# A change to a kernel

A Trainium2 kernel in Tile. Each change is traced through the code before it is run; then its result is given, and at the end why.

## The inputs

From the reference program:

~~~python
D_MODEL = 1024
BATCH = 1
SEQ = 1024
DEPTH = 1
N_MEM = 256
EPS = 1e-6
MIX_WIDTH = D_MODEL
M_HEADS = 4
M_WIDTH = MIX_WIDTH // 2
M_DV = M_WIDTH // M_HEADS
M_DK = M_DV // 2
CONV_K = 4
CHUNK = 64
F_BIAS_LO = 3.0
F_BIAS_HI = 6.0
A_HEADS = 4
A_DV = 128
A_WIDTH = A_HEADS * A_DV
Q_LORA = 256
KV_LORA = 128
NOPE_DIM = 128
ROPE_DIM = 64
A_QK = NOPE_DIM + ROPE_DIM
ROPE_THETA = 10000.0
Q_BLOCK = 128
IN_SPLITS = (M_WIDTH, M_WIDTH, M_WIDTH, M_HEADS, M_HEADS, Q_LORA, KV_LORA, ROPE_DIM)
IN_COLS = sum(IN_SPLITS)
X_HEADS = 4
X_HD = 128
X_WIDTH = X_HEADS * X_HD
D_FF = 4 * D_MODEL
kernel_name = "hybrid_mlstm_mla_memxattn_block"
~~~

The reference program's inputs, by name, type and shape:

~~~text
x: float32 [1, 1024, 1024]
mem: float32 [1, 256, 1024]
positions: int32 [1, 1024]
norm_mix_g: float32 [1, 1024]
w_in: float32 [1, 1024, 1992]
conv_w: float32 [1, 4, 512]
conv_b: float32 [1, 512]
wq_m: float32 [1, 4, 128, 64]
wk_m: float32 [1, 4, 128, 64]
b_igate: float32 [1, 4]
b_fgate: float32 [1, 4]
m_out_g: float32 [1, 4, 128]
cq_norm_g: float32 [1, 256]
ckv_norm_g: float32 [1, 128]
w_uq: float32 [1, 256, 768]
w_ukv: float32 [1, 128, 1024]
qk_norm_q: float32 [1, 192]
qk_norm_k: float32 [1, 192]
a_out_g: float32 [1, 4, 128]
w_out: float32 [1, 1024, 1024]
norm_x_g: float32 [1, 1024]
norm_mem_g: float32 [1, 1024]
wq_x: float32 [1, 1024, 512]
wkv_x: float32 [1, 1024, 1024]
xq_norm_g: float32 [1, 128]
xk_norm_g: float32 [1, 128]
wo_x: float32 [1, 512, 1024]
norm_ffn_g: float32 [1, 1024]
w_ff1: float32 [1, 1024, 4096]
w_ff2: float32 [1, 4096, 1024]
~~~

## The kernel

This version passes the check below. Parts that the changes do not touch are left out, as marked.

~~~python
from contextlib import ExitStack
import concourse.bass as bass
import concourse.tile as tile
from concourse import mybir
from concourse.masks import make_identity
F32 = mybir.dt.float32
F32R = mybir.dt.float32r
BF16 = mybir.dt.bfloat16
I32 = mybir.dt.int32
AF = mybir.ActivationFunctionType
ALU = mybir.AluOpType
AX = mybir.AxisListType
PSUM = bass.MemoryType.PSUM
DRAM = bass.MemoryType.DRAM
EPS = 1e-6
P = 128
NK = 8
HT = 512
NEG = -1.0e30
PASSES = ((0, 0), (0, 1), (1, 0))
VEC = {}
_o = 0
# ... lines 23 to 26 left out
NVEC = _o
ROW = {"bg": (0, 8), "qr": (8, 72), "kr": (72, 136), "inv": (136, 168)}
NROW = 168
class Engine:
    def __init__(self, eng, log, fixed, per):
        self.eng, self.log, self.fixed, self.per = eng, log, fixed, per
    def __getattr__(self, name):
        f = getattr(self.eng, name)
        def call(*args, **kw):
            out = args[0] if args else kw["out"]
            n = 1
            for d in out.shape[1:]:
                n *= d
            if name == "tensor_reduce":
                n = 1
                for d in args[1].shape[1:]:
                    n *= d
            if self.per:
                self.log.append((self.eng, self.fixed + n * self.per))
            return f(*args, **kw)
        return call
class Weaver:
    def __init__(self, cap, lim, log):
        self.done, self.queue, self.active, self.now, self.n = {}, [], [], 0.0, 0
        self.free, self.lim, self.count, self.log, self.clock = dict(cap), lim, {}, log, {}
        self.hop, self.fready = 0.1, 0.0
    def settle(self, cost, final=False):
        self.now += cost
        t = self.now + self.hop
        for e, d in self.log:
            t = self.clock[e] = max(self.clock.get(e, 0.0), t) + d
            t += self.hop
        self.log.clear()
        return t
    def add(self, name, gen, need=(), prio=0, res=None):
        kind = name.rstrip("0123456789_")
        self.n += 1
        self.queue.append(dict(prio=(prio, self.n), name=name, kind=kind, gen=gen, need=tuple(need),
                               res=res or {}, ready=self.settle(0.0)))
    def take(self, **kw):
        for k, n in kw.items():
            self.free[k] -= n
            assert self.free[k] >= 0, (k, n)
    def give(self, **kw):
        for k, n in kw.items():
            self.free[k] += n
    def fits(self, res):
        return all(self.free[k] >= n for k, n in res.items())
    def pick(self, by):
        best = None
        for t in self.active + self.queue:
            if "on" not in t:
                if self.count.get(t["kind"], 0) >= self.lim.get(t["kind"], 1):
                    continue
                if any(n not in self.done for n in t["need"]):
                    continue
                t["ready"] = max([t["ready"]] + [self.done[n] for n in t["need"]])
            if not self.fits(t["res"]):
                continue
            late = max(0.0, t["ready"] - self.now)
            if late > 0 and t["ready"] >= by:
                continue
            key = (late, t["prio"])
            if best is None or key < best[0]:
                best = (key, t)
        return best and best[1]
    def step(self, by=1e9):
        t = self.pick(by)
        if t is None:
            return None
        if "on" not in t:
            t["on"] = True
            self.queue.remove(t)
            self.active.append(t)
            self.count[t["kind"]] = self.count.get(t["kind"], 0) + 1
        self.now = max(self.now, t["ready"])
        try:
            self.settle(0.0)
            c, t["res"], *free = next(t["gen"])
            t["last"] = max(t.get("last", 0.0), self.settle(c))
            t["ready"] = self.now if free and free[0] else t["last"]
            return c
        except StopIteration:
# ... lines 110 to 114 left out
    def until(self, cond):
        ok = (lambda: self.fits(cond)) if isinstance(cond, dict) else (lambda: all(n in self.done for n in cond))
        while not ok():
            assert self.step() is not None, (cond, self.free, [t["name"] for t in self.queue],
                                             [(t["name"], t["res"]) for t in self.active])
    def weave(self, fill, ratio, stop=None):
        credit = 0.0
        for c in fill:
            if c is stop:
                return
            if isinstance(c, tuple):
                ratio = c[0]
                continue
            if not isinstance(c, float):
                self.until(c)
                continue
            self.settle(c)
            credit = min(credit + c / ratio, self.cap)
            while credit > 0 or self.fready > self.now:
                d = self.step(self.fready)
                if d is None:
                    break
                credit -= d
            self.now = max(self.now, self.fready)
class Group:
    def __init__(self, w, c0, cols, act, evac, fm, nk=NK, gain=None, nblk=4, need=None, mkact=None, res=None, mark=None, pre=None, ratio=None):
        self.w, self.c0, self.cols, self.act, self.evac, self.fm = w, c0, cols, act, evac, fm
        self.nk, self.gain, self.nblk, self.need, self.mkact, self.res, self.mark, self.pre, self.ratio = (
            nk, gain, nblk, need, mkact, res, mark, pre, ratio)
class Trunk:
    def __init__(self, ctx, tc, a, out):
        self.ctx, self.tc, self.a, self.out = ctx, tc, a, out
        self.nc = tc.nc
        self.S = self.nc.sync
        self.log = []
        self.V = Engine(self.nc.vector, self.log, 0.065, 1 / 960)
        self.A = Engine(self.nc.scalar, self.log, 0.05, 1 / 1200)
        self.G = Engine(self.nc.gpsimd, self.log, 0.17, 0.17)
        self.T = Engine(self.nc.tensor, self.log, 0.0, 0.0)
    def split(self, hi, lo, src, gain=None):
        if gain is None:
            self.A.copy(hi, src)
            self.V.tensor_tensor(lo, src, hi.bitcast(F32), ALU.subtract)
        else:
            self.A.activation(hi, src, AF.Copy, scale=gain)
            self.V.scalar_tensor_tensor(lo, src, gain, hi.bitcast(F32), ALU.mult, ALU.subtract)
    def prefer(self, n, extra=0.0):
        end = []
        for e in (self.V, self.A):
            t = max(self.wv.clock.get(e.eng, 0.0), self.wv.now)
            for o, d in self.log:
                t += d if o is e.eng else 0.0
            end.append(t + e.fixed + n * e.per)
        return end[0] <= end[1] + extra + self.bias
    def copy(self, dst, src, scale=None):
# ... lines 170 to 172 left out
        if self.prefer(n):
            if scale is None:
                return self.V.tensor_copy(dst, src)
            else:
                return self.V.tensor_scalar(dst, src, scale, None, ALU.mult)
        elif scale is None:
            return self.A.copy(dst, src)
        else:
            return self.A.activation(dst, src, AF.Copy, scale=scale)
    bias = 0.29
    def vec(self, name, i):
        o = VEC[name][0] + i
        return self.vecs[:, o:o + 1]
    def raw(self, shape, name="raw"):
        return self.wp.tile(shape, F32, tag="raw", name=name, bufs=self.raw_bufs)
    def wu(self, shape, dt=F32R, name="wu"):
        return self.wp.tile(shape, dt, tag="wu", name=name, bufs=self.wu_bufs)
    def mp(self, shape=(P, HT), name="m"):
        return self.pm.tile(list(shape), F32, tag="m", name=name)
    def products(self, groups):
        T, ahead, near = self.T, self.ahead, self.near
        steps = [(g, k) for g in groups for k in range(g.nk)]
        loaded, units, ready = {}, {}, {}
        banks = [0.0] * 4
        nl = ns = 0
        ps = None
        for n, (g, k) in enumerate(steps):
            while nl < len(steps) and nl <= n + ahead:
                gg, kk = steps[nl]
                if gg.mkact is not None:
                    if gg.need is not None and nl > n:
                        if any(x not in self.wv.done for x in gg.need):
                            break
                    gg.mkact(kk, True)
                raw = self.raw([P, gg.cols])
                self.S.dma_start(raw, gg.w[kk * P:(kk + 1) * P, gg.c0:gg.c0 + gg.cols])
                loaded[nl] = raw
                nl += 1
            while ns < nl and ns <= n + near:
                gg, kk = steps[ns]
                if gg.mkact is not None:
                    gg.mkact(kk, False)
                u = self.wu([P, 2, gg.cols])
                self.split(u[:, 0], u[:, 1], loaded.pop(ns), None if gg.gain is None else self.vec(gg.gain, kk))
                ready[ns] = self.wv.settle(0.0)
                units[ns] = u
                ns += 1
            if k == 0:
                if g.mark is not None:
                    yield g.mark
                if g.ratio is not None:
                    yield (g.ratio,)
                if g.pre is not None:
                    yield from g.pre()
                if g.need is not None:
                    yield g.need
                ps = [self.pg.tile([P, HT], F32, tag="g", name="g") for _ in range(g.nblk)]
            u = units.pop(n)
            for j in range(g.nblk):
                for i, (x, y) in enumerate(PASSES):
                    st, sp = (k == 0 and i == 0), (k == g.nk - 1 and i == 2)
                    if g.fm:
                        T.matmul(ps[j], lhsT=u[:, x, j * P:(j + 1) * P], rhs=g.act[k][:, y, :], start=st, stop=sp)
                    else:
                        T.matmul(ps[j][:, :g.cols], lhsT=g.act[k][:, x, j * P:(j + 1) * P], rhs=u[:, y, :],
                                 start=st, stop=sp)
                self.wv.fready = 0.0
                if j == g.nblk - 1:
                    self.wv.fready = ready.get(n + 1, 0.0)
                elif k == 0:
                    self.wv.fready = banks[j + 1]
                yield 0.65
            if k == g.nk - 1:
                for j in range(g.nblk):
                    if g.res:
                        yield g.res
                    self.wv.settle(0.0)
                    g.evac(j, ps[j])
                    banks[j] = self.wv.settle(0.0)
                yield 0.0
    def stats_add(self, st, piece, first):
        if first:
            self.A.activation(st, piece, AF.Square)
        else:
            t = self.scr.tile([P, HT], F32, tag="sq", name="sq", bufs=1)
            self.A.activation(t, piece, AF.Square)
            self.V.tensor_tensor(st, st, t, ALU.add)
    def stats_cols(self, st, v, rstd):
        ps = self.mp((P, 4), "vps")
        for b in range(4):
            self.T.matmul(ps[:, b:b + 1], lhsT=st[:, b * P:(b + 1) * P], rhs=self.ones[:, 0:1],
                          start=True, stop=True)
        self.V.tensor_scalar(v, ps, 1.0 / 1024, EPS, ALU.mult, ALU.add)
        if rstd is not None:
            self.pow_(rstd, v)
    def pow_(self, out, v):
        n = v.shape[-1]
        self.G.tensor_tensor(out, v, self.m05[:, :n], ALU.pow)
    def pin(self, ins):
        self.tc.keep_in_program_order(ins)
    def diag4(self, dg, col4):
        for b in range(4):
            self.V.tensor_scalar_mul(dg[:, b * P:(b + 1) * P], self.ident, col4[:, b:b + 1])
    def spread(self, dst, dg):
        ps = self.mp(name="bps")
        self.T.matmul(ps, lhsT=self.ones, rhs=dg, start=True, stop=True)
        self.copy(dst, ps)
    def run(self):
        tc, nc, ctx = self.tc, self.nc, self.ctx
        V, A, G, T, S = self.V, self.A, self.G, self.T, self.S
        self.raw_bufs, self.wu_bufs = self.rb, self.wb
        self.cp = ctx.enter_context(tc.tile_pool(name="cp", bufs=1))
        rctx = ctx.enter_context(ExitStack())
        self.wp = rctx.enter_context(tc.tile_pool(name="wp", bufs=2, side="right"))
        self.ap = rctx.enter_context(tc.tile_pool(name="ap", bufs=8, side="right"))
        self.scr = rctx.enter_context(tc.tile_pool(name="scr", bufs=2, side="right"))
        self.pg = ctx.enter_context(tc.tile_pool(name="pg", bufs=4, space=PSUM))
        self.pm = ctx.enter_context(tc.tile_pool(name="pm", bufs=4, space=PSUM))
        self.dp = ctx.enter_context(tc.tile_pool(name="dp", bufs=1, space=DRAM))
        cp = self.cp
        self.vecs = cp.tile([P, NVEC], F32, tag="vecs", name="vecs")
        S.dma_start(self.vecs, self.a["vecs"])
        self.xgain = cp.tile([P, 1], F32, tag="xgain", name="xgain")
        V.tensor_scalar(self.xgain, self.vec("xqg", 0), self.vec("xkg", 0), 128.0 ** -0.5, ALU.mult, ALU.mult)
        gy = self.vecs[:, VEC["gy"][0]:VEC["gy"][0] + 4]
        V.tensor_scalar_mul(gy, gy, 0.5)
        self.ones = cp.tile([P, P], F32, tag="ones", name="ones")
        self.nc.gpsimd.memset(self.ones, 1.0)
        self.m05 = cp.tile([P, 16], F32, tag="m05", name="m05")
        self.nc.gpsimd.memset(self.m05, -0.5)
        self.ident = cp.tile([P, P], F32, tag="ident", name="ident")
        make_identity(nc, self.ident)
        warm = cp.tile([P, 1], F32, tag="warm", name="warm")
        A.activation(warm, self.ones[:, 0:1], AF.Sin)
        self.v0 = [cp.tile([P, 4], F32, tag=f"v0_{h}", name="v0") for h in range(2)]
        self.r0 = [cp.tile([P, 4], F32, tag=f"r0_{h}", name="r0") for h in range(2)]
        self.v1 = [cp.tile([P, 4], F32, tag=f"v1_{h}", name="v1") for h in range(2)]
        self.x1d = self.dp.tile([NK, P, HT], F32, tag="x1d", name="x1d")
        self.yd = self.dp.tile([8, 2, P, HT], F32, tag="yd", name="yd")
# ... lines 312 to 318 left out
        self.rd = self.dp.tile([2, 4, 4, P], F32, tag="rd", name="rd")
        self.kmd = self.dp.tile([2, P, HT], F32, tag="kmd", name="kmd")
        self.vmd = self.dp.tile([2, P, HT], F32, tag="vmd", name="vmd")
        qps = [None] * 4
        with ExitStack() as mctx:
            self.mx = self.jp = mctx.enter_context(tc.tile_pool(name="mx", bufs=1, reuse_waits="tile"))
            groups = (self.w_in(0) + self.w_in(1) + self.mem_kv() + self.w_out(0)
                      + [self.q_group(0, lambda j, ps: qps.__setitem__(j, ps))])
            groups[self.cut].mark = "attention"
            for g, r in zip(groups, self.ratio):
                g.ratio = r
            fill = self.products(groups)
            with ExitStack() as actx:
                self.mm = actx.enter_context(tc.tile_pool(name="mm", bufs=1, reuse_waits="tile"))
# ... lines 333 to 337 left out
            with ExitStack() as actx:
                self.mm = actx.enter_context(tc.tile_pool(name="mb", bufs=1, reuse_waits="tile"))
                assert wv.free["s2"] == self.s2
                wv.free["s2"] = self.s2 = self.s2b
                self.attention()
                wv.weave(fill, self.ratio[self.cut])
                wv.until(["fin%d" % b for b in range(8)])
        with ExitStack() as lctx:
            pool = lambda c, n, **kw: c.enter_context(tc.tile_pool(name=n, bufs=1, reuse_waits="tile", **kw))
# ... lines 347 to 352 left out
            self.x2d = self.dp.tile([2, NK, P, HT], F32, tag="x2d", name="x2d")
            self.hd = [self.dp.tile([16, P, HT], F32, tag=f"hd{i}", name="hd") for i in range(7)]
# ... lines 355 to 366 left out
    def big(self, tag, name, dt=F32, shape=(P, 2, HT)):
        pool = {"M": "accp", "W": "accp", "x0": "xb1", "x1": "xb2"}.get(tag, "ffa")
        return getattr(self, pool).tile(list(shape), dt, tag=tag, name=name, bufs=self.bufs[tag])
    bufs = dict(M=2, W=6, x0=8, x1=20, u=4, raw=3, L=4, L2=3)
    ratio = (1.416, 1.465, 1.465, 1.465, 1.465, 0.678, 1.0, 1.0, 0.5, 0.5, 1.186, 0.61, 0.915)
# ... lines 372 to 382 left out
    def mixer_consts(self):
        nc, mx, V, A, G, S = self.nc, self.mx, self.V, self.A, self.G, self.S
        self.rowp = mx.tile([P, NROW], F32, tag="rowp", name="rowp")
        S.dma_start(self.rowp, self.a["rows"].to_broadcast([P, NROW]))
        self.wqk = self.mm.tile([P, 4, P], F32, tag="wqk", name="wqk")
        S.dma_start(self.wqk, self.a["wqk"])
        self.identb = mx.tile([P, P], BF16, tag="identb", name="identb")
        V.tensor_copy(self.identb, self.ident)
        self.mask1 = mx.tile([P, P], BF16, tag="mask1", name="mask1")
# ... lines 392 to 394 left out
        self.pmk = self.mm.tile([4, 2, 2, 64], F32, tag="pmk", name="pmk")
        V.tensor_copy(self.pmk.rearrange("a p e m -> a (p e) m"),
                      self.ident[0:4, 0:4].unsqueeze(2).broadcast_to([4, 4, 64]))
        self.kgain = mx.tile([P, 1], F32, tag="kgain", name="kgain")
        V.tensor_scalar(self.kgain, self.vec("qg", 0), self.vec("kg", 0), 192.0 ** -0.5, ALU.mult, ALU.mult)
        self.rope()
        self.C = self.mm.tile([P, 2, 129], F32, tag="C", name="C")
        self.mlast = self.mm.tile([4, 1], F32, tag="mlast", name="mlast")
        self.halo = self.mm.tile([P, 4, 3], F32, tag="halo", name="halo")
        self.krz = mx.tile([P, 2, 1024], F32R, tag="krz", name="krz")
        self.nc.gpsimd.memset(self.krz[64:128, 1, :].bitcast(F32), 0.0)
    def rope(self):
        mx, V, A, G, S = self.mx, self.V, self.A, self.G, self.S
        pi = mx.tile([P, 8], I32, tag="posi", name="posi")
        S.dma_start(pi, self.a["pos"])
        pf = mx.tile([P, 8], F32, tag="posf", name="posf")
        V.tensor_copy(pf, pi)
        inv = self.rowp[:, ROW["inv"][0]:ROW["inv"][1]]
        sc = lambda n: self.mm.tile([P, 8, 32], F32, tag="s2", name=n, bufs=self.s2)
        ang, n = sc("ra"), sc("rn")
        c = self.rcos = mx.tile([P, 8, 32], F32, tag="rcos", name="rcos")
        s = self.rsin = mx.tile([P, 8, 2, 32], F32, tag="rsin", name="rsin")
# ... lines 417 to 423 left out
        PI = 3.1415925
# ... lines 425 to 435 left out
    def w_in(self, h):
        V, A, G, T, S = self.V, self.A, self.G, self.T, self.S
# ... lines 438 to 445 left out
        H = self.half[h]
        blks = [4 * h + j for j in range(4)]
        def mkact(k, load):
            if load:
                raws[k] = self.raw([P, HT], "xr")
                S.dma_start(raws[k], self.a["xT"][k * P:(k + 1) * P, h * HT:(h + 1) * HT])
                for kk in range(max(0, k - 1), k + (k == NK - 1)):
                    b, c = 4 * h + kk // 2, kk % 2
                    rows[kk] = self.raw([P, HT], "xt")
                    S.dma_start(rows[kk], self.a["x"][b * P:(b + 1) * P, c * HT:(c + 1) * HT])
                return
            t = self.ap.tile([P, 2, HT], F32R, tag="act", name="xs")
            self.split(t[:, 0], t[:, 1], raws[k], self.vec("gmix", k))
            if k == 0:
                loc["sm"] = mx_.tile([P, 8], F32, tag="xsm", name="xsm", bufs=2)
            for kk in range(max(0, k - 1), k + (k == NK - 1)):
                A.activation(rows[kk], rows[kk], AF.Square, accum_out=loc["sm"][:, kk:kk + 1])
            act[k] = t
            if k == NK - 1:
                sm = loc["sm"].rearrange("p (b c) -> p b c", c=2)
                V.tensor_tensor(v, sm[:, :, 0], sm[:, :, 1], ALU.add)
                V.tensor_scalar(v, v, 1.0 / 1024, EPS, ALU.mult, ALU.add)
                self.pow_(r, v)
                wv.add(f"rb{h}", self.x_bcast(h), prio=self.prio["rb"], res=dict(s2=2))
        def ev_misc(j, ps):
            mx = self.mx
            if j == 0:
                H["ev"] = self.mm.tile([P, 4], F32, tag="ev", name="ev", bufs=2)
                V.tensor_scalar_mul(H["ev"], v, EPS)
                H["gt"] = self.mm.tile([P, 4, 8], F32, tag="gt", name="gt", bufs=2)
            V.scalar_tensor_tensor(H["gt"][:, j, :], ps[:, 0:8], r[:, j:j + 1], self.rowp[:, 0:8], ALU.mult, ALU.add)
            wv.take(s2=1)
            raw = self.mm.tile([P, 448], F32, tag="s2", name="mraw", bufs=self.s2)
# ... lines 479 to 483 left out
        def ev_u(j, ps):
            if j == 0:
                wv.until([f"rb{h}"])
                H["q"] = self.mm.tile([P, 2, HT], F32, tag="qm", name="qm", bufs=2)
                H["k"] = self.mm.tile([P, 2, HT], F32, tag="km", name="km", bufs=2)
            wv.take(ub=1)
            ub = self.mm.tile([P, HT + 3], F32, tag="ub", name="ub", bufs=self.ub)
            V.tensor_tensor(ub[:, 3:], ps, H["rb"], ALU.mult)
            wv.add(f"u{4 * h + j}", self.conv(h, j, ub), prio=self.prio["u"], res=dict(s2=2))
            if j == 3:
                wv.give(s2=1)
        def ev_v(j, ps):
            if blks[j] >= self.v1b:
                wv.until([f"mb{blks[j] - self.v1b}"])
            t = self.mm.tile([P, 4, 129], F32, tag="V1", name="V1", bufs=self.v1b)
            self.copy(t[:, :, 0:128], ps.rearrange("p (h d) -> p h d", h=4), r[:, j:j + 1])
            self.nc.gpsimd.memset(t[:, :, 128:129], 1.0)
            b = blks[j]
            self.V1[b] = t
            wv.add(f"ma{b}", self.mlstm_a(b), [f"gates{h}"] + [f"u{x}" for x in blks]
                   + ([f"ma{b - 1}"] if b else []) + ([f"ml{b - 2}"] if b > 1 else []), prio=self.prio["ma"], res=dict(s2=1))
            wv.add(f"mb{b}", self.mlstm_b(b), [f"ma{b}"] + ([f"mb{b - 1}"] if b else []), prio=self.prio["mb"], res=dict(m=1))
        def ev_o(j, ps):
            if j == 0:
                H["rh"] = self.mm.tile([P, 4], F32, tag="rh", name="rh", bufs=2)
# ... lines 509 to 511 left out
            t = self.mm.tile([P, HT], F32, tag="o1", name="o1", bufs=self.v1b)
# ... lines 513 to 522 left out
    def x_bcast(self, h):
        self.wv.take(s2=2)
        rb = self.half[h]["rb"] = self.mm.tile([P, HT], F32, tag="s2", name="rb", bufs=self.s2)
        dg = self.mm.tile([P, HT], F32, tag="s2", name="dg", bufs=self.s2)
        self.diag4(dg, self.r0[h])
        yield 0.0, dict(m=1)
        self.spread(rb, dg)
        self.wv.give(s2=1)
        yield 0.85, {}
    def conv(self, h, j, ub):
        mx, V, A, G, T = self.mx, self.V, self.A, self.G, self.T
        H = self.half[h]
# ... lines 535 to 541 left out
        acc = self.mm.tile([P, HT], F32, tag="s2", name="acc", bufs=self.s2)
# ... lines 543 to 548 left out
        th = self.mm.tile([P, HT], F32, tag="s2", name="th", bufs=self.s2)
# ... lines 550 to 555 left out
        yield 0.0, dict(m=1)
# ... lines 557 to 562 left out
    def mla_low(self, blk, raw, ev):
        mx, V, A, G, T, S = self.mx, self.V, self.A, self.G, self.T, self.S
        b0 = blk * P
        tiny = lambda n, w, b=2: mx.tile([P, w], F32, tag=n, name=n, bufs=b)
        sm = tiny("sm", 4)
        for n, (a, b) in enumerate(((256, 384), (384, 448), (0, 256))):
            jk = self.mm.tile([P, 256], BF16, tag="jkl", name="jkl", bufs=1)
# ... lines 570 to 580 left out
        cT = mx.tile([P, 2, 3, P], F32R, tag="cT", name="cT", bufs=8)
# ... lines 582 to 584 left out
        kr = self.mm.tile([P, 1, 64], F32, tag="krr", name="krr", bufs=2)
        t3 = self.mm.tile([P, 1, 64], F32, tag="t3", name="t3", bufs=2)
# ... lines 587 to 590 left out
        yield 0.0, dict(m=1)
# ... lines 592 to 597 left out
    def wup(self, n):
        if n not in self.wups:
            i = n % 2
            if n < 2:
                raw = self.raw([P, HT], "rkv")
                self.S.dma_start(raw, self.a["w_ukv"][:, i * HT:(i + 1) * HT])
                w = self.mx.tile([P, 2, HT], F32R, tag="wkv", name="wkv", bufs=2)
                self.split(w[:, 0], w[:, 1], raw, self.vec("ckvg", 0))
            else:
                w = self.mx.tile([P, 2, 2, 384], F32R, tag="wuq", name="wuq", bufs=2)
# ... lines 608 to 613 left out
    def mla_kv(self, blk, i):
# ... lines 615 to 618 left out
        tiny = lambda n: mx.tile([P, 2], F32, tag=n, name=n, bufs=3)
# ... lines 620 to 623 left out
        ka = self.mm.tile([P, 2, P], F32, tag="s1", name="ka", bufs=self.s1)
# ... lines 625 to 634 left out
        yield 0.0, dict(m=1)
# ... lines 636 to 642 left out
    def mla_q(self, blk, i):
# ... lines 644 to 646 left out
        tiny = lambda n: mx.tile([P, 4], F32, tag=n, name=n, bufs=3)
# ... lines 648 to 653 left out
        qa = self.mm.tile([P, 2, 192], F32, tag="s15", name="qa", bufs=self.s15)
# ... lines 655 to 670 left out
        t1 = self.mm.tile([P, 2, 64], F32, tag="t1", name="t1", bufs=self.lim["q"])
        self.rotate(t1, qa[:, :, 128:192], blk, 2)
        yield 0.0, dict(m=1, qT=1)
# ... lines 674 to 677 left out
        qT = self.mm.tile([P, 2, 3, P], F32R, tag="qT", name="qT", bufs=self.qb)
# ... lines 679 to 687 left out
    def square_sum(self, m, src, sb=None):
        n = src.shape[-1]
        if sb is not None and self.prefer(n, 0.1):
            jk = self.jp.tile([P, P], BF16, tag="jkv", name="jkv", bufs=1)
            self.V.scalar_tensor_tensor(jk[:, 0:n], sb, 1.0, sb, ALU.mult, ALU.mult, accum_out=m)
        else:
            jk = self.jp.tile([P, P], BF16, tag="jk", name="jk", bufs=1)
            self.A.activation(jk[:, 0:n], src, AF.Square, accum_out=m)
    def rotate(self, o, x, blk, nh):
        V = self.V
        t = self.mm.tile([P, nh, 2, 32], F32, tag=f"rt{nh}", name="rt", bufs=1)
        xv = x.rearrange("p h (c d) -> p h c d", c=2)
        ov = o.rearrange("p h (c d) -> p h c d", c=2)
        c = self.rcos[:, blk, :].unsqueeze(1).unsqueeze(1).broadcast_to([P, nh, 2, 32])
        V.tensor_tensor(ov, xv, c, ALU.mult)
        for i in range(2):
            s = self.rsin[:, blk, i, :].unsqueeze(1).broadcast_to([P, nh, 32])
            V.tensor_tensor(t[:, :, i, :], xv[:, :, 1 - i, :], s, ALU.mult)
        V.tensor_tensor(ov, ov, t, ALU.add)
    def gates(self, h):
        mx, V, A, G, T = self.mx, self.V, self.A, self.G, self.T
        H = self.half[h]
        gt = H["gt"]
        tiny = lambda n: self.mm.tile([P, 4, 4], F32, tag=n, name=n, bufs=1)
# ... lines 712 to 727 left out
        yield 0.0, dict(m=2, s2=4)
# ... lines 729 to 732 left out
        row = lambda n: self.mm.tile([4, HT], F32, tag="s2", name=n, bufs=self.s2)
# ... lines 734 to 742 left out
        r = self.mm.tile([4, HT], F32, tag="rr", name="rr", bufs=1)
        V.tensor_tensor(r, b, m, ALU.subtract)
        self.S.dma_start(self.rd[h].rearrange("j a t -> a j t"), r.rearrange("a (j t) -> a j t", j=4))
        mp = self.mm.tile([4, 4], F32, tag="mprev", name="mprev", bufs=2)
# ... lines 747 to 757 left out
        yield 0.0, dict(m=1)
# ... lines 759 to 763 left out
        col = self.mm.tile([P, 4, 4], F32, tag="col", name="col", bufs=2)
        ex = self.mm.tile([P, 4, 12], F32, tag="ex", name="ex", bufs=2)
# ... lines 766 to 768 left out
        se = self.mm.tile([4, 4], F32, tag="se", name="se", bufs=2)
        A.activation(se, m4(sx)[:, :, 127], AF.Exp)
        self.wv.give(s2=4)
        yield 0.8, dict(m=1)
# ... lines 773 to 775 left out
        so = self.mm.tile([P, 2, 4], F32, tag="so", name="so", bufs=2)
# ... lines 777 to 779 left out
    def mlstm_a(self, blk):
        mx, V, A, G, T = self.mx, self.V, self.A, self.G, self.T
        h, j = blk // 4, blk % 4
        H = self.half[h]
# ... lines 784 to 787 left out
        s2 = lambda n, sh: self.mm.tile(sh, F32, tag="s2", name=n, bufs=self.s2)
        D = s2("D", [P, 4, P])
# ... lines 790 to 795 left out
        yield 0.0, dict(nd=1, kw=1, m=1), True
        for i in range(4):
            A.activation(D[:, i, :], D[:, i, :], AF.Exp, bias=col[:, j, i:i + 1])
        nd = self.mm.tile([P, 4, 129], F32, tag="nd", name="nd", bufs=self.nd)
        self.wv.take(nd=1, kw=1)
        kw = None
        if blk < 7:
# ... lines 803 to 805 left out
            kw = self.mm.tile([P, 4, 64], F32, tag="kw", name="kw", bufs=self.kw)
# ... lines 807 to 810 left out
        for e in range(2):
# ... lines 812 to 815 left out
            W = self.mm.tile([P, 2, P], F32, tag="W", name="W", bufs=self.W)
# ... lines 817 to 863 left out
    def mlstm_c(self, blk):
# ... lines 865 to 868 left out
        tiny = lambda n: self.mm.tile([P, 4], F32, tag=n, name=n, bufs=2)
# ... lines 870 to 888 left out
    def attention(self):
        wv = self.wv
        self.kT = self.mm.tile([P, 4, 2, 1024], F32R, tag="kT", name="kT")
        self.Va = self.mm.tile([P, 8, 4, P], F32, tag="Va", name="Va")
        for b in range(8):
# ... lines 894 to 897 left out
            for i in range(4):
                wv.add(f"at{b}_{i}", self.attn(b, i),
                       [f"q{b}_{i // 2}", f"kv{b}_{i // 2}"] + ([f"fin{b - 2}"] if b > 1 else [])
                       + ([f"at{b}_{i - 1}"] if i % 2 else []),
                       prio=self.atp + self.step * b, res=dict(m=1 + b // 4, P=1 + b // 4))
            wv.add(f"fin{b}", self.attn_fin(b), [f"at{b}_{i}" for i in range(4)], prio=self.prio["fin"])
    def attn(self, blk, i):
# ... lines 905 to 910 left out
        tiny = lambda n, w, b=2: mx.tile([P, w], F32, tag=n, name=n, bufs=b)
        if not hasattr(self, "ast"):
            self.ast = {}
        if blk not in self.ast:
            self.ast[blk] = (tiny("al", 8), tiny("ams", 4), self.mm.tile([P, 4, P], F32, tag="ya", name="ya", bufs=2))
# ... lines 916 to 919 left out
        for c, (k0, k1) in enumerate(spans):
# ... lines 921 to 925 left out
            T.matmul(pS[:, :n], lhsT=qT[:, e, 2, :], rhs=self.krz[:, 0, ks], start=False, stop=False)
            T.matmul(pS[:, :n], lhsT=qT[:, e, 2, :], rhs=self.krz[:, 1, ks], start=False, stop=not diag)
            if diag:
                T.matmul(pS[:, n - P:n], lhsT=self.mask1, rhs=self.identb, start=False, stop=True)
            V.tensor_reduce(nm[:, c:c + 1], pS[:, :n], AX.X, ALU.max, negate=True)
            pss.append((pS, n))
            yield n / 128 * 0.27, {}, not diag
        if nch == 2:
            V.tensor_tensor(nm[:, 0:1], nm[:, 0:1], nm[:, 1:2], ALU.min)
        if e == 1 and self.wv.free is not None:
            self.wv.give(qT=1)
        Ps = []
        for c, (pS, n) in enumerate(pss):
            Pt = self.mm.tile([P, HT], F32, tag="P", name="P", bufs=self.pb)
# ... lines 940 to 942 left out
        yield 0.0, dict(m=2, s2=1)
        po = self.mp((P, P), name="po")
        self.wv.take(m=1)
        for c, (pS, n) in enumerate(pss):
# ... lines 947 to 949 left out
            PT = self.mm.tile([P, HT], F32, tag="s2", name="PT", bufs=self.s2)
# ... lines 951 to 958 left out
            self.wv.give(s2=1)
            yield n / 128 * 0.22, (dict(m=1, s2=1) if c < nch - 1 else {}), True
        self.wv.give(m=1)
        self.copy(ya[:, i, :], po)
        self.square_sum(ms[:, i:i + 1], po, ya[:, i, :])
    def attn_fin(self, blk):
        mx, V, A, G, T = self.mx, self.V, self.A, self.G, self.T
        l, ms, ya = self.ast[blk]
        tiny = lambda n, w: mx.tile([P, w], F32, tag=n, name=n, bufs=2)
# ... lines 968 to 981 left out
    def w_out(self, h):
        V, S, T = self.V, self.S, self.T
        act, loc = [None] * NK, {}
        res = h == 1
        def mkact(k, load):
            if load:
                loc[k] = self.raw([P, 4, P], "yr")
                S.dma_start(loc[k], self.yd[4 * h:4 * h + 4, k // 4, :, (k % 4) * P:(k % 4 + 1) * P]
                            .rearrange("b p d -> p b d"))
                return
            ps = self.mp(name="pyT")
            for j in range(4):
                T.transpose(ps[:, j * P:(j + 1) * P], loc[k][:, j, :], self.ident)
            t = self.ap.tile([P, 2, HT], F32R, tag="act", name="yT")
            self.split(t[:, 0], t[:, 1], ps)
            act[k] = t
        def evac(g):
            def ev(j, ps):
                k = 4 * g + j
                if k == 0:
                    loc["st"] = self.scr.tile([P, HT], F32, tag="st", name="st1", bufs=1)
                xr = self.raw([P, HT], "xres")
                S.dma_start(xr, self.a["xT"][k * P:(k + 1) * P, h * HT:(h + 1) * HT])
                if not res:
                    V.tensor_tensor(xr, ps, xr, ALU.add)
                    S.dma_start(self.x1d[k], xr)
                    self.stats_add(loc["st"], xr, k == 0)
                else:
                    V.tensor_tensor(self.R[h][k], ps, xr, ALU.add)
                    self.stats_add(loc["st"], self.R[h][k], k == 0)
                if k == NK - 1:
                    self.stats_cols(loc["st"], self.v1[h], None)
            return ev
        need = [f"fin{4 * h + j}" for j in range(4)]
        w = self.a["w_out"]
        return [Group(w, 0, 512, act, evac(0), True, gain="gy", need=need, mkact=mkact),
                Group(w, 512, 512, act, evac(1), True, gain="gy")]
    def q_group(self, h, evac):
        S = self.S
        act, raws = [None] * NK, [None] * NK
        def mkact(k, load):
            if load:
                if h == 0:
                    raws[k] = self.raw([P, HT], "x1r")
                    S.dma_start(raws[k], self.x1d[k])
                return
            src = raws[k] if h == 0 else self.R[1][k]
            t = self.ap.tile([P, 2, HT], F32R, tag="act", name="x1s")
            self.split(t[:, 0], t[:, 1], src, self.vec("gx", k))
            act[k] = t
        return Group(self.a["wq_x"], 0, 512, act, evac, False, mkact=mkact)
    def memory(self, qps):
        xp, V, A, G, T, S = self.xp, self.V, self.A, self.G, self.T, self.S
        self.e1 = [xp.tile([P, 4], F32, tag=f"xe1{h}", name="xe1") for h in range(2)]
        V.tensor_scalar_mul(self.e1[0], self.v1[0], EPS)
        for j in range(4):
            self.ev_q(j, qps[j])
        for k in range(NK):
            S.dma_start(self.R[0][k], self.x1d[k])
        self.kmT = xp.tile([P, 2, 4, 256], F32R, tag="kmT", name="kmT")
        self.vmem = xp.tile([P, 2, HT], F32, tag="vmem", name="vmem")
# ... lines 1043 to 1048 left out
        def ev_q1(j, ps):
            if j == 0:
                V.tensor_scalar_mul(self.e1[1], self.v1[1], EPS)
            self.ev_q(4 + j, ps)
        self.oT = [[xp.tile([P, 2, HT], F32R, tag="oT", name="oT", bufs=4) for _ in range(4)], []]
        self.v2 = [self.cp.tile([P, 4], F32, tag=f"v2_{h}", name="v2") for h in range(2)]
        self.r2 = [self.cp.tile([P, 4], F32, tag=f"r2_{h}", name="r2") for h in range(2)]
        wo = [self.wo_groups(0), self.wo_groups(1)]
        wo[1][0].mark = "ffn"
        groups = self.w_out(1) + [self.q_group(1, ev_q1)] + wo[0] + wo[1]
        for g, r in zip(groups, self.dratio):
            g.ratio = r
        fill = self.products(groups)
        self.wv.weave(fill, 1.0, "ffn")
        self.wv.until([f"xa{b}" for b in range(8)])
        return fill
    def wo_groups(self, h):
        V, R = self.V, self.R
        loc = {}
        self.x2need = []
        def evac(g):
            def ev(j, ps):
                k = 4 * g + j
                V.tensor_tensor(R[h][k], ps, R[h][k], ALU.add)
                self.S.dma_start(self.x2d[h, k], R[h][k])
                if k == 0:
                    loc["st"] = self.scr.tile([P, HT], F32, tag="st", name="st2", bufs=1)
                self.stats_add(loc["st"], R[h][k], k == 0)
                if k == NK - 1:
                    self.wv.add(f"xs{h}", self.stats_x2(h, loc["st"]), prio=self.prio["xs"], res=dict(m=1),
                                need=[] if h else ["ffa"])
                    for n, kk in (("B1", 0), ("B2", 4)) if h == 0 else (("T1", 0), ("T2", 4), ("T3", 0), ("B22", 4), ("T4", 0)):
                        self.wv.add("x" + n, self.sums_x2(h, n, kk), self.x2need + [f"xs{h}", "xb2" if h else "ffa"],
                                    prio=self.prio["xn"], res={} if self.x2need else dict(m=1))
                        self.x2need = ["x" + n]
                    self.x2need = []
            return ev
        need = [f"xa{4 * h + j}" for j in range(4)]
        return [Group(self.a["wo_x"], g * 512, 512, self.oT[h], evac(g), True, nk=4, need=need if g == 0 else None)
                for g in range(2)]
    def stats_x2(self, h, st):
        self.stats_cols(st, self.v2[h], self.r2[h])
        yield 0.3, {}
    def sums_x2(self, h, n, k0):
        V, R, X = self.V, self.R, self.X
# ... lines 1094 to 1100 left out
        def sub(o, a, b):
            V.tensor_tensor(o, a, b, ALU.subtract)
        B11, B21, B12, B22 = R[0][:4], R[0][4:], R[1][:4], R[1][4:]
        for k in range(4):
# ... lines 1105 to 1107 left out
            if n == "T1":
                sub(B11[k], B12[k], B11[k])
            elif n == "T2":
                sub(B11[k], B22[k], B11[k])
            elif n == "T3":
                sub(B12[k], B22[k], B12[k])
            elif n == "T4":
                sub(B21[k], B21[k], B11[k])
            src = {"B1": B11, "B2": B21, "T1": B11, "T2": B11, "T3": B12, "B22": B22, "T4": B21}[n][k]
# ... lines 1117 to 1120 left out
    def ev_q(self, b, ps):
        pv = ps.rearrange("p (h d) -> p h d", h=4)
        qs = self.xp.tile([P, 4, P], F32, tag="xq", name="xq", bufs=4)
        m = self.xp.tile([P, 4], F32, tag="xm", name="xm", bufs=4)
        self.copy(qs, pv)
        for n in range(4):
            self.square_sum(m[:, n:n + 1], pv[:, n, :], qs[:, n, :])
        self.wv.add(f"xa{b}", self.xattn(b, qs, m), [], prio=self.prio["xa"], res=dict(m=1, xqT=1))
    def xattn(self, b, qs, m):
        xp, V, A, G, T, S = self.xp, self.V, self.A, self.G, self.T, self.S
        h, j = b // 4, b % 4
        oT = self.oT[h]
        if not oT:
            oT.extend(self.ap.tile([P, 2, HT], F32R, tag="act", name="oT1", bufs=8) for _ in range(4))
        tiny = lambda n, w=4: xp.tile([P, w], F32, tag=n, name=n, bufs=3)
# ... lines 1136 to 1141 left out
        qT = xp.tile([P, 2, HT], F32R, tag="xqT", name="xqT", bufs=2)
        self.split(qT[:, 0], qT[:, 1], pt)
        self.wv.take(xqT=1)
        yield 0.45, dict(m=2, xP=1)
        self.wv.take(xP=1, m=2)
        nm, l = tiny("xnm"), tiny("xl")
        Pt = xp.tile([P, 4, 256], F32, tag="xP", name="xP", bufs=2)
# ... lines 1149 to 1168 left out
        yield 0.0, dict(m=1, xPT=1)
        self.wv.take(xPT=1)
        PT = xp.tile([P, 2, HT], F32, tag="xPT", name="xPT", bufs=2)
# ... lines 1172 to 1188 left out
    def mem_kv(self):
        V, A, G, T, S = self.V, self.A, self.G, self.T, self.S
        act, raws, loc = [None] * NK, {}, {}
        xp = self.mx
        rm = xp.tile([P, 2], F32, tag="rm", name="rm")
        em = xp.tile([P, 2], F32, tag="em", name="em")
        s2 = lambda n, sh: self.mm.tile(sh, F32, tag="s2", name=n, bufs=self.s2)
        def mkact(k, load):
            c, i = k // 2, k % 2
            if i:
                return
            if load:
                raws[c] = self.raw([P, 2, 256], "memr")
                for n in range(2):
                    S.dma_start(raws[c][:, n, :], self.a["memT"][(k + n) * P:(k + n + 1) * P, :])
                return
            if k == 0:
                loc["st"] = self.scr.tile([P, HT], F32, tag="st", name="stm", bufs=1)
            st = loc["st"]
            t = self.ap.tile([P, 2, 2, 256], F32R, tag="act", name="memh")
            for n in range(2):
                self.split(t[:, 0, n], t[:, 1, n], raws[c][:, n], self.vec("gmem", k + n))
                act[k + n] = t[:, :, n, :]
            self.stats_add(st, raws[c].rearrange("p a b -> p (a b)"), c == 0)
            if c == 3:
                V.tensor_tensor(st[:, 0:256], st[:, 0:256], st[:, 256:512], ALU.add)
                ps = self.mp((P, 2), "vpm")
                for b in range(2):
                    T.matmul(ps[:, b:b + 1], lhsT=st[:, b * P:(b + 1) * P], rhs=self.ones[:, 0:1], start=True, stop=True)
                vm = xp.tile([P, 2], F32, tag="vm", name="vm")
                V.tensor_scalar(vm, ps, 1.0 / 1024, EPS, ALU.mult, ALU.add)
                self.pow_(rm, vm)
                V.tensor_scalar_mul(em, vm, EPS)
        def ktask(j, kr, m):
            s = xp.tile([P, 4], F32, tag="xs4", name="xs4", bufs=2)
# ... lines 1224 to 1235 left out
        def ev_k(j, ps):
            pv = ps.rearrange("p (h d) -> p h d", h=4)
            kr = s2("xkr", [P, 4, P])
            self.wv.take(s2=1)
            m = xp.tile([P, 4], F32, tag="xm4", name="xm4", bufs=2)
            self.copy(kr, pv)
            for n in range(4):
                self.square_sum(m[:, n:n + 1], pv[:, n, :], kr[:, n, :])
            self.wv.add(f"mk{j}", ktask(j, kr, m), prio=self.prio["mk"])
        def ev_v(j, ps):
            t = s2("vm", [P, HT])
            A.activation(t, ps, AF.Copy, scale=rm[:, j:j + 1])
            S.dma_start(self.vmd[j], t)
# ... lines 1249 to 1251 left out
    NQ, LEAD = 8, 3
    def w1_tile(self, q, b, tag):
        f, d = b // 10 - 1, b % 10 - 1
        t = self.big(tag, "w1r", F32, (P, 4, 256))
        c0 = q * 512 + f * 256
        self.S.dma_start(t, self.a["w1"][d * 512:(d + 1) * 512, c0:c0 + 256].rearrange("(n p) c -> p n c", p=P))
        return t
    def w1_halves(self, src, e):
        u = self.big("u", "w1u", F32R)
        v = lambda x: u[:, x].rearrange("p (n c) -> p n c", n=4)
        self.split(v(0), v(1), src[:, :, e * P:(e + 1) * P])
        return u
    def ff1(self, u, X, ps, go_on=False):
        for k in range(4):
            for n, (x, y) in enumerate(PASSES):
                self.T.matmul(ps, lhsT=u[:, x, k * P:(k + 1) * P], rhs=X[k][:, y, :],
                              start=not go_on and k == 0 and n == 0, stop=k == 3 and n == 2, skip_group_check=go_on)
    def bank(self, m):
        return self.mp(name="gf") if m else self.pg.tile([P, HT], F32, tag="g", name="gf")
    def ffn_setup(self):
        self.X, self.C, self.W, self.us = {}, {}, {}, {}
        q0 = range(self.LEAD)
        self.steps = ([(q, i, e) for q in q0 for i in range(2) for e in range(2)]
                      + [(q, i, e) for q in range(self.NQ) for i in range(2 if q in q0 else 0, 7) for e in range(2)])
        self.load_w1(0, 11, "raw", True)
        self.load_w1(0, 12, "raw", True)
    def load_w1(self, q, b, tag="W", lead=False):
        self.W[q, b, lead] = self.w1_tile(q, b, tag)
    def early(self, q, i, e, u):
        A, S = self.A, self.S
# ... lines 1282 to 1295 left out
    def plane(self, i, q, t):
        self.S.dma_start(self.hd[i][2 * q:2 * q + 2].rearrange("n p c -> p n c"), t)
    def ffn(self):
        V, A, T, S = self.V, self.A, self.T, self.S
        X, C, W, steps, us = self.X, self.C, self.W, self.steps, self.us
        def sub(o, a, b):
            V.tensor_tensor(o, a, b, ALU.subtract)
            return o
        ORDER = (("A11", "B11"), ("A12", "B21"), ("S1", "T1"), ("S2", "T2"), ("S3", "T3"), ("S4", "B22"),
                 ("A22", "T4"))
        late = {}
        def at(n, f):
            late.setdefault(max(n, 0), []).append(f)
# ... lines 1309 to 1314 left out
            def s1():
                t = self.big("raw" if q == 0 else "W", "S1", F32, (P, 4, 256))
                V.tensor_tensor(t, W[q, 21, False], W[q, 22, False], ALU.add)
                W[q, "S1"] = t
            def put(name, f):
                def g():
                    W[q, name] = f()
                return g
# ... lines 1323 to 1338 left out
        def prep(n):
            if n < len(steps):
                q, i, e = steps[n]
                a = ORDER[i][0]
                lead = n < 4 * self.LEAD
                us[n] = self.w1_halves(W[q, int(a[1:]), lead] if a[0] == "A" else W[q, a], e)
        def trel(t):
            A.activation(t, t, AF.Square)
# ... lines 1347 to 1389 left out
                    def rest():
                        sub(c22, c22, c11)
                        self.plane(5, q, c22)
                    def rest2():
                        sub(c21, c21, c22)
                        self.plane(3, q, c21)
                    at(n + 1, rest)
                    at(n + 2, rest2)
        PL = (("22", 3), ("11", 0), ("S1", 4), ("S2", 5), ("S3", 6), ("S4", 2), ("12", 1))
        CONT = (3, 4, 5)
        SET = (1, 0, 1, 0, 0, 1, 0)
        B, hr, u2 = {}, {}, {}
        def load_b(n):
            b, j = ("22", "11", "21", "12")[n // 8], n % 8
            o, f = int(b[0]) - 1, int(b[1]) - 1
            t = self.big("x0" if n < 8 else "x1" if n < 28 else "L", "w2r")
            r0 = j * 512 + f * 256
            S.dma_start(t, self.a["w2"][r0:r0 + 256, o * HT:(o + 1) * HT].rearrange("(n p) c -> p n c", p=P))
            B[b, j] = t
        units = [(i, c) for i in range(7) for c in range(16)]
        hl = [0]
        def load_h(n):
            while hl[0] <= n and hl[0] < len(units):
                i, c = units[hl[0]]
                t = self.big("raw", "hr")
                S.dma_start(t, self.hd[PL[i][1]][c:c + 2].rearrange("n p c -> p n c"))
                hr[i, c], hr[i, c + 1] = t[:, 0], t[:, 1]
                hl[0] += 2
        def prep2(n):
            if n < len(units):
                i, c = units[n]
                w = self.big("u", "w2u", F32R)
                self.split(w[:, 0], w[:, 1], B[PL[i][0], c // 2][:, c % 2])
                h = self.big("L2", "hu", F32R)
                self.split(h[:, 0], h[:, 1], hr.pop((i, c)))
                u2[n] = w, h
# ... lines 1426 to 1440 left out
        def acc_tiles():
            ts = [self.big("M" if n < 2 else "W", "acc") for n in range(8)]
            for n, a in enumerate(("Y", "U", "Z", "W")):
                acc[a] = [ts[2 * n + o // 2][:, o % 2] for o in range(4)]
        def resid(a, c, h):
            for o in range(4):
                S.dma_start(acc[a][o], self.x2d[h, 4 * c + o])
        def add(o, a, b):
            V.tensor_tensor(o, a, b, ALU.add)
        def store(o, a, c, h, q=slice(0, HT)):
            r = 4 * c + o
            S.dma_start(self.out[r * P:(r + 1) * P, h * HT:(h + 1) * HT][:, q], acc[a][o][:, q])
        def mms(i, c, o, w, h):
            for n, (x, y) in enumerate(PASSES):
                go_on = i in CONT
                T.matmul(banks[SET[i]][o], lhsT=w[:, x, o * P:(o + 1) * P], rhs=h[:, y, :],
                         start=not go_on and c == 0 and n == 0, stop=c == 15 and n == 2, skip_group_check=go_on)
        def evac2(i, o):
            U, Y, Z, R = (acc[a][o] for a in "UYZW")
# ... lines 1460 to 1481 left out
        N = len(steps)
# ... lines 1483 to 1486 left out
        NEED = (["xB1"], ["xB2"], ["xT1"], ["xT2"], ["xT3"], ["xB22"], ["xT4"])
# ... lines 1488 to 1535 left out
    cols = lambda t: np.reshape(t, (-1, P)).T
# ... lines 1537 to 1554 left out
def trunk(tc, a, out):
    with ExitStack() as ctx:
        Trunk(ctx, tc, a, out).run()
def kernel(**inputs):
# ... lines 1559 to 1565 left out
    for name, v in _inputs(inputs).items():
        arrays[f"in_{name}_dram"] = v
        a[name] = nc.dram_tensor(f"in_{name}_dram", v.shape, _mybir.dt.from_np(v.dtype), kind="ExternalInput").ap()
    out = nc.dram_tensor("out_0_dram", (1024, 1024), _mybir.dt.float32, kind="ExternalOutput").ap()
# ... lines 1570 to 1574 left out
~~~

## The check

Each version is built for the chip and then run in the instruction-level simulator with its race detector on. The run must end, and the outputs must be finite and agree with the reference within bounds. A version can fail by a data race, a semaphore race, a deadlock, NaN or inf, wrong values, a read of memory that it has not written, or a refusal by the build. The simulator fills memory that was never written with NaN and refuses most reads of bytes that still belong to an earlier tile. Tile gives a tile its slot at its first write; tiles of one tag take their slots in the order in which the code first writes them, while other ready work may be reordered; a deadlock over slots is found when the kernel is built.

## Change 1, to the kernel above

~~~diff
--- before.py
+++ after.py
@@ -137,10 +137,11 @@
                 credit -= d
             self.now = max(self.now, self.fready)
 class Group:
-    def __init__(self, w, c0, cols, act, evac, fm, nk=NK, gain=None, nblk=4, need=None, mkact=None, res=None, mark=None, pre=None, ratio=None):
+    def __init__(self, w, c0, cols, act, evac, fm, nk=NK, gain=None, nblk=4, need=None, mkact=None, res=None, mark=None, pre=None, ratio=None, from_k=0):
         self.w, self.c0, self.cols, self.act, self.evac, self.fm = w, c0, cols, act, evac, fm
         self.nk, self.gain, self.nblk, self.need, self.mkact, self.res, self.mark, self.pre, self.ratio = (
             nk, gain, nblk, need, mkact, res, mark, pre, ratio)
+        self.from_k = from_k
 class Trunk:
     def __init__(self, ctx, tc, a, out):
         self.ctx, self.tc, self.a, self.out = ctx, tc, a, out
@@ -200,7 +201,7 @@
             while nl < len(steps) and nl <= n + ahead:
                 gg, kk = steps[nl]
                 if gg.mkact is not None:
-                    if gg.need is not None and nl > n:
+                    if gg.need is not None and nl > n and kk >= gg.from_k:
                         if any(x not in self.wv.done for x in gg.need):
                             break
                     gg.mkact(kk, True)
@@ -224,9 +225,11 @@
                     yield (g.ratio,)
                 if g.pre is not None:
                     yield from g.pre()
-                if g.need is not None:
+                if g.need is not None and g.from_k == 0:
                     yield g.need
                 ps = [self.pg.tile([P, HT], F32, tag="g", name="g") for _ in range(g.nblk)]
+            elif g.need is not None and k == g.from_k:
+                yield g.need
             u = units.pop(n)
             for j in range(g.nblk):
                 for i, (x, y) in enumerate(PASSES):
@@ -1014,7 +1017,7 @@
             return ev
         need = [f"fin{4 * h + j}" for j in range(4)]
         w = self.a["w_out"]
-        return [Group(w, 0, 512, act, evac(0), True, gain="gy", need=need, mkact=mkact),
+        return [Group(w, 0, 512, act, evac(0), True, gain="gy", need=need, mkact=mkact, from_k=4),
                 Group(w, 512, 512, act, evac(1), True, gain="gy")]
     def q_group(self, h, evac):
         S = self.S
~~~

### Trace

1. Hunks in order.
   - `Group.__init__` gains `from_k=0`, stored as `self.from_k`; no memory is touched.
   - The load loop in `products` tests `need` only when `kk >= gg.from_k`; it governs tag `raw` and DRAM `yd`.
   - The step body yields `need` at k == 0 only if `from_k == 0`, otherwise at `k == g.from_k`; it touches the four banks of tag `g`.
   - `w_out` passes `from_k=4` to its first group, for h = 0 and h = 1.

2. Which bytes does each k read? `self.yd[4 * h:4 * h + 4, k // 4, ...]` selects index 0 for k = 0..3 and index 1 for k = 4..7. `yd` is `[8, 2, P, HT]`. The writers sit in omitted lines. However, in the old code the first step has `nl == n`, so `nl > n` is false and k = 0 is loaded before `yield g.need`. The passing version therefore needs plane 0 filled before the `fin` tasks, while `need` names exactly `fin0..fin3`. Plane 0 belongs to the mLSTM side and plane 1 to attention.

3. Are k = 1..3 safe before `fin`? They read other column slices of plane 0 for the same four blocks. The first `mm` pool closes before `attention()` is called, so the mLSTM work using it likely precedes attention. If `cut` is the first `mem_kv` group, 16 steps separate it from `w_out`. The `cut` and `ahead` values are not printed, but `q_group` reads `x1d[4..7]` only after the second `w_out` evacuation, which keeps `ahead` to about 4. These loads find written bytes.

4. Can pausing at k = 4 hold something attention needs? The group holds four `pg` banks with accumulations open, and attention allocates through `mp`, tag `m`. Its matmuls target other banks, so the `first_mm` clearing described in the Trainium skill's PSUM page (one bank and the written quadrants) leaves them alone. No new two-group bank appears.

5. Do the early `pyT` tiles block tag `m`? Each is filled by four transposes from `loc[k]` and read by `split`, needing no later `m` tile. The old code already placed k = 0's `pyT` before the wait, without a resource count. Four more short tiles form no printed cycle. Tag `act` has 8 slots, and the eight `yT` tiles replace `memh` tiles already consumed by `mem_kv`.

6. Does the moved wait precede the plane 1 read? Number the group's steps n = s..s+7.
   - By n = s, loads for kk = 0..3 pass; kk = 4, once the lookahead reaches it, has `nl > n` and breaks if a `fin` is missing.
   - At n = s+3, `nl` = s+4 is still greater than n, so the break repeats if a `fin` is still missing.
   - At n = s+4, `nl == n`. The condition `gg.need is not None and nl > n and kk >= gg.from_k` is false, so `gg.mkact(4, True)` issues the DMA from `yd[0:4, 1]`.
   - The same pass runs `gg.mkact(4, False)` and `split`. Only afterwards does `elif g.need is not None and k == g.from_k: yield g.need` run the remaining `fin` tasks.

7. Does Tile repair that order? It derives dependencies from traced accesses. A `fin` traced after the load becomes a write that follows the read, so the load gets unwritten DRAM for that block. `nl > n` was harmless at k = 0 because plane 0 is attention-free; at k = 4 it is not.

8. Is the condition met: some `fin0..3` missing when s+4 starts? `mem_kv` runs at ratio 0.5, apparently after attention is queued. Steps s..s+3 add 16 yields of 0.65, or 10.4, which at ratio 1.186 gives about 8.8 of task credit. Attention for blocks 0..3 costs at least 10 units × 4 heads × 0.49 ≈ 19.6, plus the q and kv tasks. Credit is capped and `step(self.fready)` may return None on late tasks. The printed lines do not settle the count: unseen costs decide it.

9. The second use, h = 1, runs after `wv.until(["fin%d" % b for b in range(8)])`, so all its names are done. Other groups keep `from_k = 0` and their old behaviour.

10. Ranking: the only fault found is the k = 4 load ahead of its wait. It is conditional on pacing; if every `fin0..3` is finished by s+4, the version works. Having the wait moved four steps later only matters if `fin` runs late, which favours the failure somewhat. The forecast is a read of unwritten `yd` bytes, which would carry NaN onward.

Verdict before the run: it reads memory that it has not written, or goes out of bounds (chance of passing: 42 in 100).

### Result

The version produced NaN or inf.

~~~text
NonfiniteError: yd_98 has 32768 nan elements, 50%
~~~

## Trying a fix

Step 6 found it. The 32768 NaN elements, 50%, fit half of the 65536 in one `yr` load of `yd`: two blocks of 128 × 128 unwritten, likely the last two `fin` outputs. The wait must precede the load loop at `from_k`.

~~~diff
--- before.py
+++ after.py
@@ -199,4 +199,6 @@
         ps = None
         for n, (g, k) in enumerate(steps):
+            if g.need is not None and 0 < g.from_k == k:
+                yield g.need
             while nl < len(steps) and nl <= n + ahead:
                 gg, kk = steps[nl]
@@ -229,6 +231,4 @@
                     yield g.need
                 ps = [self.pg.tile([P, HT], F32, tag="g", name="g") for _ in range(g.nblk)]
-            elif g.need is not None and k == g.from_k:
-                yield g.need
             u = units.pop(n)
             for j in range(g.nblk):
~~~

Lookahead still stops at k = 4, and the step's own load now follows `fin0` to `fin3`. Everything traced before that point is unchanged and has already built without a slot deadlock. Blocks 4 to 7 may still hold `m` tiles when the later `pyT` tiles come, as in the passing kernel, but at shifted moments. The four `g` banks stay open across the wait. That slot risk, and unseen plane 0 writers, are what remains. Chance of passing: 84 in 100.

The patched version passed the check.

The run confirms that waiting before the load loop removes the NaN; it was not run on a chip. It does not show which blocks were missing: "likely the last two `fin` outputs" rests on left-out writers. The patch cures the order and keeps the early k = 0 to 3 work. It gives up issuing the fifth step's weight load and splits before the wait. The k = 0 exemption through `nl > n` stays for groups with `from_k` 0.

## Why change 1 failed

A wait yielded by a generator protects only the accesses traced after it. The rule comes from the code: `yield g.need` is what runs the pending `fin` tasks, and a store traced after a load can only follow it. Before the change, every plane 1 load of the group was traced after the `fin` tasks it needs: lookahead issued one only when they were done, and otherwise `yield g.need` at k == 0 came first. The current step's exemption let through only k = 0, which reads plane 0. A chip (not run) would load old DRAM contents for those blocks, so it is harmed.

The trace in hindsight. Step 6 decided it, and step 7 drew the consequence. One side claim is false: step 5 has the eight `yT` tiles replace `memh` tiles, but `mkact` in `mem_kv` returns at odd k and makes only four `memh` tiles, so at most four of the eight `yT` tiles can take their slots. The failure does not turn on it.

The result settles step 8's open doubt: part of one load was unwritten, so some of the four `fin` tasks had not run at the fifth step. Steps 2 and 3 rested on left-out writers of `yd` and on the unprinted `cut` and `ahead`; step 8 rested on unseen task costs. The plane split was inferred from the passing kernel's early k = 0 load. The patched version still loads k = 0 to 3 with no wait and passes, which bears that split out for the order in which this kernel is traced.

To carry over. When a wait in a prefetching generator is moved to a later step, check whether that step's own load can still be issued in the same pass before the wait, especially through a test such as `nl > n` that exempts the current step.
